# A change to a kernel

A Trainium2 kernel in Tile for eight cores. Each change is traced through the code before it is run; then its result is given, and at the end why.

## The reference

~~~python
import jax, jax.numpy as jnp
from jax import lax
import numpy as np
D_MODEL = 1024
BATCH = 1
SEQ = 1024
DEPTH = 1
PLE_DIM = 256
HG_HEADS = 4
HG_DK = 128
HG_DV = 128
HG_KW = HG_HEADS * HG_DK
HG_VW = HG_HEADS * HG_DV
HG_CHUNK = 64
FOX_HEADS = 8
FOX_DH = 64
FOX_W = FOX_HEADS * FOX_DH
FOX_BLOCK = 128
D_FF = ((-(-8 * D_MODEL // 3) + 255) // 256) * 256
EPS = 1e-6
OFF_HG_Q = 0
OFF_HG_F = OFF_HG_Q + HG_KW
OFF_HG_I = OFF_HG_F + HG_KW
OFF_HG_G = OFF_HG_I + HG_VW
OFF_FOX_Q = OFF_HG_G + HG_VW
OFF_FOX_K = OFF_FOX_Q + FOX_W
OFF_FOX_V = OFF_FOX_K + FOX_W
OFF_FOX_F = OFF_FOX_V + FOX_W
OFF_GATE = OFF_FOX_F + FOX_HEADS
IN_COLS = OFF_GATE + 2 * D_MODEL
kernel_name = "hgrn2_fox_gated_hybrid"
def rms_norm(x, g):
    xf = x.astype(jnp.float32)
    y = xf * lax.rsqrt(jnp.mean(xf * xf, axis=-1, keepdims=True) + EPS)
    return (y * g.astype(jnp.float32)).astype(x.dtype)
def hgrn2_mixer(q, f_logit, i, g, lb, o_gain):
    B, S, _ = q.shape
    f32 = jnp.float32
    qf = jax.nn.silu(q.astype(f32))
    fg = lb + (1.0 - lb) * jax.nn.sigmoid(f_logit.astype(f32))
    kf = 1.0 - fg
    logf = jnp.log(fg)
    vf = i.astype(f32)
    n = S // HG_CHUNK
    def to_chunks(t, d):
        return t.reshape(B, n, HG_CHUNK, HG_HEADS, d).transpose(1, 0, 3, 2, 4)
    qc = to_chunks(qf, HG_DK)
    kc = to_chunks(kf, HG_DK)
    vc = to_chunks(vf, HG_DV)
    bc = jnp.cumsum(to_chunks(logf, HG_DK), axis=3)
    causal = jnp.tril(jnp.ones((HG_CHUNK, HG_CHUNK), dtype=bool))[:, :, None]
    def step(state, xs):
        qt, kt, vt, bt = xs
        inter = jnp.einsum('bhtc,bhcv->bhtv', qt * jnp.exp(bt), state)
        diff = bt[:, :, :, None, :] - bt[:, :, None, :, :]
        decay = jnp.exp(jnp.where(causal, diff, -jnp.inf))
        scores = jnp.einsum('bhtc,bhsc,bhtsc->bhts', qt, kt, decay)
        intra = jnp.einsum('bhts,bhsv->bhtv', scores, vt)
        b_last = bt[:, :, -1:, :]
        new_state = (jnp.exp(b_last[:, :, 0, :])[..., None] * state
                     + jnp.einsum('bhsc,bhsv->bhcv', kt * jnp.exp(b_last - bt), vt))
        return new_state, inter + intra
    s0 = jnp.zeros((B, HG_HEADS, HG_DK, HG_DV), f32)
    _, o = lax.scan(step, s0, (qc, kc, vc, bc))
    o = o.transpose(1, 0, 3, 2, 4).reshape(B, S, HG_HEADS, HG_DV)
    o = rms_norm(o, o_gain).reshape(B, S, HG_VW)
    o = o * jax.nn.silu(g.astype(f32))
    return o.astype(q.dtype)
def forgetting_attention(q, k, v, f_logit, f_bias, q_gain, k_gain):
    B, S, _ = q.shape
    f32 = jnp.float32
    def heads(t):
        return t.reshape(B, S, FOX_HEADS, FOX_DH).transpose(0, 2, 1, 3)
    qh = rms_norm(heads(q), q_gain).astype(f32)
    kh = rms_norm(heads(k), k_gain).astype(f32)
    vh = heads(v)
    logf = jax.nn.log_sigmoid(f_logit.astype(f32) + f_bias.astype(f32))
    c = jnp.cumsum(logf, axis=1).transpose(0, 2, 1)
    scale = FOX_DH ** -0.5
    outs = []
    for blk in range(S // FOX_BLOCK):
        t0 = blk * FOX_BLOCK
        t1 = t0 + FOX_BLOCK
        s = jnp.einsum('bhtd,bhsd->bhts', qh[:, :, t0:t1], kh[:, :, :t1]) * scale
        s = s + c[:, :, t0:t1, None] - c[:, :, None, :t1]
        mask = (t0 + jnp.arange(FOX_BLOCK))[:, None] >= jnp.arange(t1)[None, :]
        s = jnp.where(mask, s, -jnp.inf)
        pr = jax.nn.softmax(s, axis=-1).astype(vh.dtype)
        outs.append(jnp.einsum('bhts,bhsd->bhtd', pr, vh[:, :, :t1]))
    o = jnp.concatenate(outs, axis=2)
    return o.transpose(0, 2, 1, 3).reshape(B, S, FOX_W)
def setup_float32(seed: int = 0) -> dict:
    key = jax.random.key(0)
    ks = jax.random.split(key, 24)
    f32 = jnp.float32
    def w(k, shape, fan_in):
        return jax.random.normal(k, shape, f32) * (fan_in ** -0.5)
    def gain(k, shape):
        return 1.0 + 0.02 * jax.random.normal(k, shape, f32)
    return {
        "x": jax.random.normal(ks[0], (BATCH, SEQ, D_MODEL), f32),
        "p": jax.random.normal(ks[1], (DEPTH, BATCH, SEQ, PLE_DIM), f32),
        "norm_mix_g": gain(ks[2], (DEPTH, D_MODEL)),
        "w_in": w(ks[3], (DEPTH, D_MODEL, IN_COLS), D_MODEL),
        "hg_lb_logits": 0.1 * jax.random.normal(ks[4], (DEPTH + 1, HG_KW), f32),
        "hg_onorm_g": gain(ks[5], (DEPTH, HG_DV)),
        "fox_f_bias": jax.random.uniform(ks[6], (DEPTH, FOX_HEADS), f32, minval=1.0, maxval=4.0),
        "fox_q_norm_g": gain(ks[7], (DEPTH, FOX_DH)),
        "fox_k_norm_g": gain(ks[8], (DEPTH, FOX_DH)),
        "w_branch_a": w(ks[9], (DEPTH, HG_VW, D_MODEL), HG_VW),
        "w_branch_b": w(ks[10], (DEPTH, FOX_W, D_MODEL), FOX_W),
        "w_out": w(ks[11], (DEPTH, D_MODEL, D_MODEL), D_MODEL),
        "norm_ffn_g": gain(ks[12], (DEPTH, D_MODEL)),
        "w_ffn_gate": w(ks[13], (DEPTH, D_MODEL, D_FF), D_MODEL),
        "w_ffn_up": w(ks[14], (DEPTH, D_MODEL, D_FF), D_MODEL),
        "w_ffn_down": w(ks[15], (DEPTH, D_FF, D_MODEL), D_FF),
        "norm_ple_g": gain(ks[16], (DEPTH, D_MODEL)),
        "w_ple_gate": w(ks[17], (DEPTH, D_MODEL, D_MODEL), D_MODEL),
        "w_ple_proj": w(ks[18], (DEPTH, PLE_DIM, D_MODEL), PLE_DIM),
    }
def reference_float32(x, p, norm_mix_g, w_in, hg_lb_logits, hg_onorm_g, fox_f_bias, fox_q_norm_g,
              fox_k_norm_g, w_branch_a, w_branch_b, w_out, norm_ffn_g, w_ffn_gate, w_ffn_up,
              w_ffn_down, norm_ple_g, w_ple_gate, w_ple_proj):
    lower_bounds = jnp.cumsum(jax.nn.softmax(hg_lb_logits.astype(jnp.float32), axis=0), axis=0)
    for layer in range(DEPTH):
        h = rms_norm(x, norm_mix_g[layer])
        z = h @ w_in[layer]
        y_a = hgrn2_mixer(z[..., OFF_HG_Q:OFF_HG_F], z[..., OFF_HG_F:OFF_HG_I],
                          z[..., OFF_HG_I:OFF_HG_G], z[..., OFF_HG_G:OFF_FOX_Q],
                          lower_bounds[layer], hg_onorm_g[layer])
        y_b = forgetting_attention(z[..., OFF_FOX_Q:OFF_FOX_K], z[..., OFF_FOX_K:OFF_FOX_V],
                                   z[..., OFF_FOX_V:OFF_FOX_F], z[..., OFF_FOX_F:OFF_GATE],
                                   fox_f_bias[layer], fox_q_norm_g[layer], fox_k_norm_g[layer])
        gate_a = jax.nn.sigmoid(z[..., OFF_GATE:OFF_GATE + D_MODEL])
        gate_b = jax.nn.sigmoid(z[..., OFF_GATE + D_MODEL:IN_COLS])
        merged = gate_a * (y_a @ w_branch_a[layer]) + gate_b * (y_b @ w_branch_b[layer])
        x = x + merged @ w_out[layer]
        hf = rms_norm(x, norm_ffn_g[layer])
        x = x + (jax.nn.silu(hf @ w_ffn_gate[layer]) * (hf @ w_ffn_up[layer])) @ w_ffn_down[layer]
        hp = rms_norm(x, norm_ple_g[layer])
        x = x + jax.nn.sigmoid(hp @ w_ple_gate[layer]) * (p[layer] @ w_ple_proj[layer])
    return x
_drawn_inputs = setup_float32
def setup_float32(seed=0):
    import zlib
    import numpy as np
    out = dict(_drawn_inputs(seed))
    spreads = {}
    factors = {'norm_mix_g': 5.052,
     'hg_lb_logits': 8.0,
     'hg_onorm_g': 7.57,
     'fox_q_norm_g': 8.0,
     'fox_k_norm_g': 8.0,
     'norm_ffn_g': 14.751,
     'norm_ple_g': 200.0,
     'w_ple_gate': 22.848,
     'p': 8.0,
     'w_ple_proj': 8.0}
    for name, (base, spread) in spreads.items():
        noise = np.random.default_rng([zlib.crc32(name.encode()), seed]).standard_normal(out[name].shape)
        drawn = base * np.exp(spread * noise) if base else spread * noise
        out[name] = __import__('jax').numpy.asarray(drawn.astype(out[name].dtype))
    for name, factor in factors.items():
        out[name] = (out[name] * factor).astype(out[name].dtype)
    return out
def setup_inputs():
    return {k: jnp.asarray(v).astype(jnp.bfloat16) for k, v in setup_float32(0).items()}
def reference(**inputs):
    out = reference_float32(**{k: v.astype(jnp.float32) for k, v in inputs.items()})
    return jax.tree.map(lambda v: v.astype(jnp.bfloat16), out)
~~~

## The kernel

This version passes the check below. Parts that the changes do not touch are left out, as marked.

~~~python
import numpy as np
import ml_dtypes
import concourse.bass as bass
import concourse.tile as tile
from concourse import mybir
from concourse.replica_groups import PhysicalAddress, get_dma_mask_from_physical, logical_to_physical_core_id
BF = mybir.dt.bfloat16
FH = mybir.dt.float16
F32 = mybir.dt.float32
U8 = mybir.dt.uint8
AF = mybir.ActivationFunctionType
ALU = mybir.AluOpType
AX = mybir.AxisListType
EPS = 1e-6
def input_shard_spec():
    return {}
def _tables():
    i = np.arange(128)
    s, t = i[:, None], i[None, :]
    neg = -1e30
    idn = np.eye(128, dtype=np.float32)
    mask_n = np.where(t > s, neg, 0.0)
# ... lines 23 to 32 left out
def kernel(tc, ins, outs):
    nc = tc.nc
    V, S, P, T = nc.vector, nc.scalar, nc.gpsimd, nc.tensor
# ... lines 36 to 40 left out
    D = bass.ds
# ... lines 42 to 46 left out
    with st:
        const = st.enter_context(tc.tile_pool(name="const", bufs=1))
        ring = st.enter_context(tc.tile_pool(name="ring", bufs=10))
        ps = st.enter_context(tc.tile_pool(name="ps", bufs=1, space=bass.MemoryType.PSUM))
        mix = ExitStack()
        mx = mix.enter_context(tc.tile_pool(name="mix", bufs=1, side="right"))
        early = ExitStack()
        ea = early.enter_context(tc.tile_pool(name="early", bufs=1))
        def psm():
            return ps.tile([128, 512], F32, name="m", tag="m", bufs=5)
        def pst(dt=FH):
            return ps.tile([128, 8, 128], dt, name="t", tag="t", bufs=2)
        bfc = const.tile([128, 384], BF, name="bfc")
        fhc = const.tile([128, 128], FH, name="fhc")
        f32c = const.tile([128, 256], F32, name="f32c")
        u8c = const.tile([128, 256], U8, name="u8c")
        halfc = const.tile([128, 1], F32, name="halfc")
        gainr = const.tile([26, 128], BF, name="gainr")
        gain = const.tile([128, 26], F32, name="gain")
        xo = const.tile([128, 1024], BF, name="xo")
        po = const.tile([128, 256], BF, name="po")
        fqg = const.tile([128, 64], BF, name="fqg")
        fkg = const.tile([128, 64], BF, name="fkg")
        gg = const.tile([128, 64], F32, name="gg")
        fb = const.tile([128, 1], BF, name="fb")
        ong = const.tile([128, 128], BF, name="ong")
        idb, idh = bfc[:, 0:128], fhc[:, :]
        nhalf = const.tile([128, 8], F32, name="nhalf")
        zc = const.tile([128, 1], F32, name="zc")
        V.memset(nhalf[:], -0.5)
        V.memset(zc[:], 0.0)
        epsc = const.tile([128, 1], F32, name="epsc")
        V.memset(epsc[:], EPS)
        wraw = ea.tile([128, 8, 706], BF, name="wraw")
        wv = w_in.rearrange("(k p) c -> p k c", p=128)
        V.memset(wraw[:, :, 321:322], 0.0)
        xs = [ea.tile([128, 1024], BF, name="xt", tag="xt", bufs=8) for _ in range(8)]
        def load_x(i):
            base = (half if i < 4 else oth) * 512 + (i % 4) * 128
            nc.sync.dma_start(out=xs[i][:], in_=x[D(base, 128), :])
        def load_w(eng, o, src, n):
            eng.dma_start(out=wraw[:, :, o : o + n], in_=wv[:, :, D(src, n)])
        sp = nc.sync
        S.dma_start(out=bfc[:], in_=bfc_d[:, :])
        load_x(0)
        S.dma_start(out=gainr[0:8, :], in_=ins["norm_mix_g"][0].rearrange("(k p) -> k p", p=128))
        S.dma_start(out=gainr[24:26, :], in_=ins["hg_lb_logits"][:, D(head * 128, 128)])
# ... lines 94 to 114 left out
        pay_a = const.tile([128, 8, 128], FH, name="pay_a")
        pay_b = const.tile([128, 8, 64], FH, name="pay_b")
        rcv_a = const.tile([128, 8, 128], FH, name="rcv_a")
        rcv_b = const.tile([128, 8, 64], FH, name="rcv_b")
        sga = const.tile([128, 2048], FH, name="sga")
        pp = const.tile([128, 1024], FH, name="pp")
        hg = const.tile([128, 8, 128], FH, name="hg")
        P.memset(pay_a[:], 0.0)
        def wtile(pieces, pool=None, after=None):
            t = (pool or ring).tile([128, 8, 512], BF, name="w", tag="w")
            if after is not None:
                P.tensor_copy(t[0:1, 0, 0:512:256], after)
            for dst, src in pieces(t):
                nc.sync.dma_start(out=dst, in_=src)
            return t
        kp = lambda ap: ap.rearrange("(k p) c -> p k c", p=128)
        def w_gu(n, pool=None, after=None):
            return wtile(lambda t: [(t[:, :, 0:256], kp(ins["w_ffn_gate"][0][:, n * 256 : n * 256 + 256])), (t[:, :, 256:512], kp(ins["w_ffn_up"][0][:, n * 256 : n * 256 + 256]))], pool, after)
        def w_dn(n, pool=None, after=None):
            m = 4 if n < 5 else 2
            return wtile(lambda t: [(t[:].rearrange("p (k a) c -> p k (a c)", a=2)[:, 0:m, :], kp(ins["w_ffn_down"][0][n * 512 : n * 512 + m * 128, :]))], pool, after)
        def w_gate(n):
            return wtile(lambda t: [(t[:], kp(w_in[:, 3592 + n * 512 : 4104 + n * 512]))])
# ... lines 138 to 147 left out
        wgu, wdn = {}, {}
        wgu[0] = w_gu(0)
        V.tensor_copy(fhc[:], bfc[:, 0:128])
        wsc = mx.tile([128, 8, 706], FH, name="wsc")
        def scale_w(a, b, ks=range(8), act=()):
            for k in ks:
                if k in act:
                    S.activation(wsc[:, k, a:b], wraw[:, k, a:b], AF.Copy, scale=gain[:, k : k + 1])
                else:
                    V.tensor_scalar(wsc[:, k, a:b], wraw[:, k, a:b], gain[:, k : k + 1], None, ALU.mult)
        hT = mx.tile([128, 8, 1024], FH, name="hT")
        qx = mx.tile([128, 8, 64], FH, name="qx")
        kx = mx.tile([128, 8, 64], FH, name="kx")
        vv = mx.tile([128, 8, 192], FH, name="vv")
        vf = mx.tile([128, 8, 65], FH, name="vf")
        gs = mx.tile([128, 4, 128], FH, name="gs")
        lgl = mx.tile([128, 8], F32, name="lgl")
        qT = mx.tile([67, 1024], FH, name="qT")
        kT = mx.tile([67, 1024], FH, name="kT")
        ss = mx.tile([128, 8], F32, name="ss")
        rs = mx.tile([128, 8], F32, name="rs")
        rq = mx.tile([128, 8, 2], F32, name="rq")
        def stat(i):
            S.activation(pp[:], xs[i][:], AF.Square, scale=1.0 / 32, accum_out=ss[:, i : i + 1])
            P.tensor_scalar(rs[:, i : i + 1], ss[:, i : i + 1], EPS, None, ALU.add)
            P.tensor_tensor(out=rs[:, i : i + 1], in0=rs[:, i : i + 1], in1=nhalf[:, 0:1], op=ALU.pow)
        def norm_x(i):
            xn = ea.tile([128, 1024], FH, name="xn", tag="xn", bufs=3)
            V.tensor_scalar(xn[:], xs[i][:], rs[:, i : i + 1], None, ALU.mult)
            return xn
        def norm_t(xn):
            tp = pst()
            for k in range(8):
                T.transpose(tp[:, k, :], xn[:, k * 128 : (k + 1) * 128], idh)
            return tp
        def norm_e(i, tp, evac):
            evac(hT[:, :, i * 128 : (i + 1) * 128], tp[:])
        def proj_mm(i, pa=None, a=0, b=321):
            pa = pa or psm()
            for k in range(8):
                T.matmul(pa[:, a:b], hT[:, k, i * 128 : (i + 1) * 128], wsc[:, k, a:b], start=(k == 0), stop=(k == 7))
            return pa
        def proj_sq(i, pa):
            for h in range(2):
                j2 = mx.tile([128, 64], FH, name="j2", tag="j2", bufs=2)
                S.activation(j2[:], pa[:, h * 64 : h * 64 + 64], AF.Square, scale=0.125, accum_out=rq[:, i, h : h + 1])
        def proj_rq(i):
            S.activation(rq[:, i, :], rq[:, i, :], AF.Ln, bias=epsc[:])
            S.activation(rq[:, i, :], rq[:, i, :], AF.Exp, scale=-0.5)
        def proj_v(i, pa):
            S.copy(vv[:, i, :], pa[:, 128:320])
        def proj_lgl(i, pa):
            V.tensor_scalar(lgl[:, i : i + 1], pa[:, 320:321], fb[:], None, ALU.add)
        def proj_qk(i, pa):
            if i < 6:
                proj_lgl(i, pa)
            V.scalar_tensor_tensor(qx[:, i, :], pa[:, 0:64], rq[:, i, 0:1], gg[:], ALU.mult, ALU.mult)
            V.tensor_scalar(kx[:, i, :], pa[:, 64:128], rq[:, i, 1:2], None, ALU.mult)
        def proj_rq_pool(i):
            P.tensor_scalar(rq[:, i, :], rq[:, i, :], EPS, None, ALU.add)
            P.tensor_tensor(out=rq[:, i, :], in0=rq[:, i, :], in1=nhalf[:, 0:2], op=ALU.pow)
        def proj_gs_a(i, pa):
            S.activation(gs[:, i, :], pa[:, 322:450], AF.Sigmoid)
        def proj_gs_m(i, pa):
            V.tensor_tensor(out=gs[:, i, :], in0=gs[:, i, :], in1=pa[:, 322:450], op=ALU.mult)
        kx3 = mx.tile([128, 8, 3], FH, name="kx3")
        lg = mx.tile([128, 8], F32, name="lg")
        la = mx.tile([128, 8], F32, name="la")
        le = mx.tile([128, 8], F32, name="le")
        ncs = mx.tile([128, 8], F32, name="ncs")
        P.memset(kx3[:, :, 0:1], 1.0)
        P.memset(le[:, 0:1], 0.0)
        def c_in():
            V.tensor_copy(lg[:, D(half * 4, 4)], lgl[:, 0:4])
            V.tensor_copy(lg[:, D(oth * 4, 4)], lgl[:, 4:8])
            V.tensor_scalar(la[:], lg[:], -1.0, None, ALU.mult)
            V.tensor_tensor(out=la[:], in0=la[:], in1=lg[:], op=ALU.max)
            V.tensor_scalar(lg[:], lg[:], 0.0, None, ALU.min)
        def c_ls():
            S.activation(la[:], la[:], AF.Exp, scale=-1.0)
            S.activation(la[:], la[:], AF.Ln, bias=1.0)
            V.tensor_tensor(out=lg[:], in0=lg[:], in1=la[:], op=ALU.subtract)
            V.tensor_tensor_scan(le[:, 1:8], lg[:, 0:7], zc[:].to_broadcast([128, 7]), 0.0, ALU.add, ALU.add)
        def c_sum():
            pc = psm()
            T.matmul(pc[:, 0:8], f32c[:, 0:128], lg[:], start=True, stop=False)
            T.matmul(pc[:, 0:8], f32c[:, 128:256], le[:], start=False, stop=True)
            V.tensor_scalar(ncs[:], pc[:, 0:8], -1.0, None, ALU.mult)
            V.tensor_copy(kx3[:, :, 1], ncs[:])
            V.tensor_tensor(out=kx3[:, :, 2], in0=ncs[:], in1=kx3[:, :, 1], op=ALU.subtract)
        def fox_t(lh):
            o = half if lh == 0 else oth
            tp = pst()
            for i in range(4):
                T.transpose(tp[0:64, i, :], qx[:, lh * 4 + i, :], idh)
                T.transpose(tp[0:64, 4 + i, :], kx[:, lh * 4 + i, :], idh)
            V.tensor_copy(qT[0:64, D(o * 512, 512)].rearrange("p (i t) -> p i t", i=4), tp[0:64, 0:4, :])
            V.tensor_copy(kT[0:64, D(o * 512, 512)].rearrange("p (i t) -> p i t", i=4), tp[0:64, 4:8, :])
            P.tensor_copy(vf[:, D(o * 4, 4), 0:64], vv[:, lh * 4 : lh * 4 + 4, 0:64])
        lb = const.tile([128, 2], F32, name="lb")
        ldif = const.tile([128, 1], F32, name="ldif")
        noml = const.tile([128, 1], F32, name="noml")
        Bo = mx.tile([128, 513], F32, name="Bo")
        B2 = mx.tile([128, 513], F32, name="B2")
        ko = mx.tile([128, 512], FH, name="ko")
        ke = mx.tile([128, 512], FH, name="ke")
        sg = mx.tile([128, 512], F32, name="sg")
        sq = mx.tile([128, 512], FH, name="sq")
        qs = mx.tile([128, 512], FH, name="qs")
        qe = mx.tile([128, 512], FH, name="qe")
        qh = sq
        k2 = mx.tile([128, 512], FH, name="k2")
        dec = mx.tile([128, 4], F32, name="dec")
        kn = mx.tile([128, 4, 128], FH, name="kn")
        kn2 = mx.tile([128, 3, 128], FH, name="kn2")
        Ss = [mx.tile([128, 128], F32, name="S%d" % j) for j in range(3)]
        Sb = [mx.tile([128, 128], BF, name="Sb%d" % j) for j in range(4)]
        X = {w: mx.tile([128, 512], FH, name="X%d" % w) for w in (64, 32, 16, 8)}
        qd = mx.tile([128, 512], BF, name="qd")
        kd = mx.tile([128, 512], BF, name="kd")
        zt = mx.tile([128, 128], FH, name="zt")
# ... lines 269 to 273 left out
        def dtile():
            return mx.tile([128, 512], F32, name="d", tag="d", bufs=5)
        def win(ap, w):
            return ap.rearrange("p (n w) -> p n w", w=w)
        Bt = Bo[:, 1:513]
        def diff(eng, w, first):
            d = dtile()
            eng.tensor_tensor(out=win(d[:], w), in0=win(Bt, w), in1=Bo[:, first:513:w].unsqueeze(2).to_broadcast([128, 512 // w, w]) if first else Bo[:, 0:512:w].unsqueeze(2).to_broadcast([128, 512 // w, w]), op=ALU.subtract)
            return d
        def H_in(a):
            pz = psm()
            for k in range(8):
                T.matmul(pz[:], wsc[:, k, a : a + 128], hT[:, k, 0:512], start=(k == 0), stop=(k == 7))
            return pz
        def H_scan():
            S.preload_act_table_set("natural_log_exp_and_others")
            S.activation(Bo[:, 1:513], sg[:], AF.Ln, scale=lb[:, 1:2], bias=lb[:, 0:1])
            V.tensor_tensor_scan(Bo[:, 1:513], Bo[:, 1:513], zc[:].to_broadcast([128, 512]), 0.0, ALU.add, ALU.add)
        def H_inter_q():
            d = diff(P, 128, 0)
            S.activation(qe[:], d[:], AF.Exp)
        def H_inter_k():
            d = diff(P, 128, 128)
            S.activation(k2[:, 0:384], d[:, 0:384], AF.Exp, scale=-1.0)
            P.tensor_tensor(out=k2[:, 0:384], in0=k2[:, 0:384], in1=ko[:, 0:384], op=ALU.mult)
        def H_kv_a():
            tp = pst()
            for j in range(3):
                T.transpose(tp[:, j, :], k2[:, j * 128 : (j + 1) * 128], idh)
            return tp
        def H_kv_a_ev(tp):
            S.copy(kn2[:], tp[:, 0:3, :])
        def H_kv_b():
            skv = psm()
            for j in range(3):
                T.matmul(skv[:, j * 128 : (j + 1) * 128], kn2[:, j, :], vv[:, j, 64:192], start=True, stop=True)
            V.tensor_copy(Ss[0][:], skv[:, 0:128])
            P.tensor_copy(Sb[1][:], Ss[0][:])
            for j in range(2):
                V.scalar_tensor_tensor(Ss[j + 1][:], Ss[j][:], dec[:, j + 1 : j + 2], skv[:, (j + 1) * 128 : (j + 2) * 128], ALU.mult, ALU.add)
                P.tensor_copy(Sb[j + 2][:], Ss[j + 1][:])
        def H_qh():
            S.activation(qh[:], Bt, AF.Exp)
            P.tensor_tensor(out=qh[:], in0=qh[:], in1=qs[:], op=ALU.mult)
        def H_level(w, eng, mul=V):
            H_level_exp(w, diff(eng, 2 * w, w), mul)
        def H_level_exp(w, d, mul):
            e3 = win(X[w][:], 2 * w)
            S.activation(e3[:, :, 0:w], win(d[:], 2 * w)[:, :, 0:w], AF.Exp, scale=-1.0)
            S.activation(e3[:, :, w : 2 * w], win(d[:], 2 * w)[:, :, w : 2 * w], AF.Exp)
            mul.tensor_tensor(out=e3[:, :, 0:w], in0=e3[:, :, 0:w], in1=win(ko[:], 2 * w)[:, :, 0:w], op=ALU.mult)
            mul.tensor_tensor(out=e3[:, :, w : 2 * w], in0=e3[:, :, w : 2 * w], in1=win(qs[:], 2 * w)[:, :, w : 2 * w], op=ALU.mult)
        def H_diag_exp(d):
            S.activation(qd[:], d[:], AF.Exp)
            S.activation(kd[:], d[:], AF.Exp, scale=-1.0)
        def gate_mm(n, k0, k1, pz=None):
            if pz is None:
                pz = ps.tile([128, 512], F32, name="g", tag="g", bufs=1)
            for k in range(k0, k1):
                T.matmul(pz[:], hg[:, k, :], wgate[n][:, k, :], start=(k == 0), stop=(k == 7))
            return pz
        def gate(n):
            pz = gate_mm(n, 0, 8)
            S.copy(sga[:, n * 512 : n * 512 + 512], pz[:])
        poT = const.tile([128, 2, 128], BF, name="poT")
        def p_proj_a():
            tp = pst(BF)
            for k in range(2):
                T.transpose(tp[:, k, :], po[:, k * 128 : k * 128 + 128], idb)
            S.copy(poT[:], tp[:, 0:2, :])
        def p_proj_b(n):
            wppv = wpp[:].rearrange("p a b -> p (a b)")
            pz = psm()
            for k in range(2):
                T.matmul(pz[:], poT[:, k, :], wppv[:, k * 1024 + n * 512 : k * 1024 + n * 512 + 512], start=(k == 0), stop=(k == 1))
            return pz
        def p_proj_c(n, pz):
            S.activation(pp[:, n * 512 : n * 512 + 512], pz[:], AF.Copy, scale=0.5)
        ET = mybir.EngineType
# ... lines 353 to 359 left out
        tp = norm_t(norm_x(0))
# ... lines 361 to 364 left out
        tp = norm_t(norm_x(1))
        stat(2)
        V.tensor_tensor(out=gg[:], in0=fqg[:], in1=fkg[:], op=ALU.mult)
# ... lines 368 to 373 left out
        tp = norm_t(xn2)
# ... lines 375 to 380 left out
        tp = norm_t(xn3)
# ... lines 382 to 393 left out
        tp = norm_t(xn4)
# ... lines 395 to 416 left out
        tp = norm_t(xn5)
        xn6 = norm_x(6)
        gps = ps.tile([128, 26], BF, name="gg", tag="g", bufs=1)
        T.transpose(gps[:], gainr[:], bfc[0:26, 0:26])
        V.tensor_copy(gain[:, 8:26], gps[:, 8:26])
        V.tensor_tensor(out=ldif[:], in0=gain[:, 24:25], in1=gain[:, 25:26], op=ALU.subtract)
# ... lines 423 to 432 left out
        P.tensor_tensor(out=gs[:], in0=gs[:], in1=ong[:].unsqueeze(1).to_broadcast([128, 4, 128]), op=ALU.mult)
        V.tensor_tensor(out=hg[:], in0=hT[:, :, D(head * 128, 128)], in1=gain[:, 0:8].unsqueeze(2).to_broadcast([128, 8, 128]), op=ALU.mult)
        tp = norm_t(xn6)
# ... lines 436 to 438 left out
        tp = norm_t(xn7)
        norm_e(7, tp, V.tensor_copy)
        H_scan()
        V.tensor_tensor(out=qs[:], in0=sq[:], in1=pzq[:], op=ALU.mult)
        fox_t(0)
        dq, dk, d64, d16 = diff(P, 128, 0), diff(P, 128, 128), diff(P, 128, 64), diff(P, 32, 16)
# ... lines 445 to 449 left out
        d32 = diff(V, 64, 32)
# ... lines 451 to 460 left out
        P.tensor_tensor(out=k2[:, 0:384], in0=k2[:, 0:384], in1=ko[:, 0:384], op=ALU.mult)
        V.tensor_tensor(out=qe[:], in0=qe[:], in1=qs[:], op=ALU.mult)
        proj_lgl(6, pa6)
        dd = diff(P, 8, 4)
        pa = proj_mm(7)
        proj_lgl(7, pa)
# ... lines 467 to 472 left out
        V.tensor_tensor(out=dec[:], in0=Bo[:, 128:513:128], in1=Bo[:, 0:512:128], op=ALU.subtract)
        S.activation(dec[:], dec[:], AF.Exp)
        H_level_exp(64, d64, P)
        d8 = diff(P, 16, 8)
        early.close()
        ringb = st.enter_context(tc.tile_pool(name="ringb", bufs=3, reuse_waits="tile"))
        lt = mix.enter_context(tc.tile_pool(name="late", bufs=1, side="right", reuse_waits="tile"))
        wgu[1] = w_gu(1)
        wdn[0] = w_dn(0)
        wgu[2] = w_gu(2, ringb)
        sc = lt.tile([128, 512], FH, name="sc")
        def H_scores_a():
            pA = ps.tile([128, 512], F32, name="g", tag="g", bufs=1)
            T.matmul(pA[:], zt[:], qs[:], start=True, stop=False, skip_group_check=True)
            for j in range(4):
                for w in (64, 32, 16):
                    for i in range(64 // w):
                        a = 2 * w * i
                        kk = j * 128 + a
                        T.matmul(pA[a : a + w, kk + w : kk + 2 * w], X[w][:, kk : kk + w], X[w][:, kk + w : kk + 2 * w], start=False, stop=True, skip_group_check=True)
            S.copy(sc[:], pA[:])
        def H_scores_d(l, r):
            pX = psm()
            for j in range(4):
                c = slice(j * 128, (j + 1) * 128)
                T.matmul(pX[:, c], l[:, c], r[:, c], start=True, stop=True)
            return pX
        def H_merge(k, pX):
            v4 = lambda ap: ap.rearrange("p (j t) -> p j t", j=4)
            V.copy_predicated(v4(sc[:]), u8c[:, 128 * k : 128 * k + 128].unsqueeze(1).to_broadcast([128, 4, 128]), v4(pX[:]))
        ya = k2
        def H_out_mm():
            po_ = ps.tile([128, 512], F32, name="g", tag="g", bufs=1)
            for j in range(4):
                c = slice(j * 128, (j + 1) * 128)
                T.matmul(po_[:, c], sc[:, c], vv[:, j, 64:192], start=True, stop=False)
                if j:
                    T.matmul(po_[:, c], qe[:, c], Sb[j][:], start=False, stop=False)
                T.matmul(po_[:, c], qh[:, c], Sb[0][:], start=False, stop=True)
            return po_
        def H_out_sq(po_):
            sso = lt.tile([128, 4], F32, name="sso")
            for j in range(4):
                junk = lt.tile([128, 128], FH, name="junk", tag="junk", bufs=2)
                S.activation(junk[:, 0:128], po_[:, j * 128 : (j + 1) * 128], AF.Square, scale=128 ** -0.5, accum_out=sso[:, j : j + 1])
            S.activation(sso[:], sso[:], AF.Ln, bias=epsc[:])
            S.activation(sso[:], sso[:], AF.Exp, scale=-0.5)
            return sso
        def H_fin(po_, sso):
            tp = pst()
            for j in range(4):
                c = slice(j * 128, (j + 1) * 128)
                V.scalar_tensor_tensor(ya[:, c], po_[:, c], sso[:, j : j + 1], gs[:, j, :], ALU.mult, ALU.mult)
                T.transpose(tp[:, j, :], ya[:, j * 128 : (j + 1) * 128], idh)
            V.tensor_copy(pay_a[:, D(half * 4, 4), :], tp[:, 0:4, :])
        mm = lt.tile([128, 8, 2], F32, name="mm")
        nm = lt.tile([128, 8], FH, name="nm")
        def F_max(i, b):
            n = (i + 1) * 128
            c0, c1 = b * 512, min(n, b * 512 + 512)
            last = c1 == n
            sp_ = psm()
            T.matmul(sp_[:, 0 : c1 - c0], qT[:, i * 128 : n], kT[:, c0:c1], start=True, stop=not last)
            if last:
                T.matmul(sp_[:, c1 - c0 - 128 : c1 - c0], idb, bfc[:, 128:256], start=False, stop=True)
            V.reduce_max(mm[:, i, b : b + 1], sp_[:, 0 : c1 - c0], AX.X)
        def F_neg(h):
            s4 = slice(h * 4, h * 4 + 4)
            if h:
                V.tensor_tensor(out=mm[:, s4, 0], in0=mm[:, s4, 0], in1=mm[:, s4, 1], op=ALU.max)
            V.tensor_scalar(nm[:, s4], mm[:, s4, 0], -1.0, None, ALU.mult)
        def F_mrow(h):
            tp = pst()
            for i in range(4):
                T.transpose(tp[64:65, i, :], nm[:, h * 4 + i : h * 4 + i + 1], idh)
            V.tensor_copy(qT[64:65, h * 512 : h * 512 + 512].rearrange("p (i t) -> p i t", i=4), tp[64:65, 0:4, :])
        pT = [lt.tile([128, 1024 - 128 * j], FH, name="pT%d" % j) for j in range(8)]
        def F_exp(h, j):
            t0, t1 = max(j * 128, h * 512), h * 512 + 512
            sp_ = psm()
            dg = t0 == j * 128
            T.matmul(sp_[:, 0 : t1 - t0], kT[:, j * 128 : j * 128 + 128], qT[:, t0:t1], start=True, stop=not dg)
            if dg:
                T.matmul(sp_[:, 0:128], idb, bfc[:, 256:384], start=False, stop=True)
            S.activation(pT[j][:, t0 - j * 128 : t1 - j * 128], sp_[:, 0 : t1 - t0], AF.Exp)
        def F_pv(i):
            ov = psm()
            for j in range(i + 1):
                T.matmul(ov[:, 0:65], pT[j][:, (i - j) * 128 : (i - j + 1) * 128], vf[:, j, :], start=(j == 0), stop=(j == i))
            rd = lt.tile([128, 1], F32, name="rd", tag="rd", bufs=3)
            V.reciprocal(rd[:], ov[:, 64:65])
            V.tensor_scalar(pay_b[:, i, :], ov[:, 0:64], rd[:], None, ALU.mult)
        xch = tc.collective(replica_groups=[list(range(8))], shared_outs=[rcv_a[:], rcv_b[:]], sems=2)
        cc = xch.__enter__()
        e2 = sg
        e2b = lt.tile([128, 512], FH, name="e2b")
        pf = psm()
        for k in range(8):
            T.matmul(pf[:], wsc[:, k, 578:706], hT[:, k, 512:1024], start=(k == 0), stop=(k == 7))
        proj_qk(7, pa)
        H_kv_a_ev(H_kv_a())
        pz0 = gate_mm(0, 0, 2)
        c_sum()
        fox_t(1)
        gate_mm(0, 2, 5, pz0)
        tp = pst()
        for i in range(8):
            T.transpose(tp[64:67, i, :], kx3[:, i, :], idh)
        S.copy(kT[64:67, 0:512].rearrange("p (i t) -> p i t", i=4), tp[64:67, 0:4])
        S.copy(kT[64:67, 512:1024].rearrange("p (i t) -> p i t", i=4), tp[64:67, 4:8])
        gate_mm(0, 5, 8, pz0)
        S.activation(e2[:], pf[:], AF.Abs)
        S.activation(e2[:], e2[:], AF.Exp, scale=-1.0)
        S.activation(e2[:], e2[:], AF.Ln, bias=1.0)
        S.copy(sga[:, 0:512], pz0[:])
        for i in range(4):
            F_max(i, 0)
        pz1 = gate_mm(1, 0, 2)
        H_level_exp(32, d32, P)
        H_level_exp(16, d16, P)
        F_neg(0)
        V.scalar_tensor_tensor(e2[:], pf[:], 0.0, e2[:], ALU.min, ALU.subtract)
        F_max(4, 0)
        gate_mm(1, 2, 4, pz1)
        F_mrow(0)
        F_max(4, 1)
        F_max(5, 0)
        gate_mm(1, 4, 8, pz1)
        S.activation(e2[:], e2[:], AF.Exp)
        S.activation(B2[:, 0:512], e2[:], AF.Ln, scale=lb[:, 1:2], bias=lb[:, 0:1])
        S.copy(sga[:, 512:1024], pz1[:])
        V.tensor_scalar(dd[:], dd[:], 80.0, -80.0, ALU.min, ALU.max)
        P.tensor_scalar(ke[:], e2[:], noml[:], lb[:, 1:2], ALU.mult, ALU.add)
        H_level_exp(8, d8, P)
        V.tensor_tensor_scan(B2[:, 0:512], B2[:, 0:512], zc[:].to_broadcast([128, 512]), 0.0, ALU.add, ALU.add)
        F_max(5, 1)
        pz2 = ps.tile([128, 512], F32, name="t2", tag="t", bufs=2)
        gate_mm(2, 0, 3, pz2)
        F_max(6, 0)
        H_diag_exp(dd)
        gate_mm(2, 3, 5, pz2)
        F_max(6, 1)
        S.activation(e2b[:], B2[:, 0:512], AF.Exp, scale=-1.0, bias=B2[:, 511:512])
        F_max(7, 0)
        P.tensor_tensor(out=qd[:], in0=qd[:], in1=qs[:], op=ALU.mult)
        P.tensor_tensor(out=kd[:], in0=kd[:], in1=ko[:], op=ALU.mult)
        S.activation(qh[:], Bt, AF.Exp)
        P.tensor_tensor(out=qh[:], in0=qh[:], in1=qs[:], op=ALU.mult)
        F_max(7, 1)
        F_exp(0, 0)
        F_exp(0, 1)
        H_scores_a()
        F_neg(1)
        V.tensor_tensor(out=ke[:], in0=ke[:], in1=e2b[:], op=ALU.mult)
        F_mrow(1)
        F_exp(0, 2)
        F_exp(0, 3)
        H_kv_b()
        pB = H_scores_d(X[8], X[8])
        H_merge(0, pB)
        F_exp(1, 0)
        F_exp(1, 1)
        gate_mm(2, 5, 8, pz2)
        S.copy(sga[:, 1024:1536], pz2[:])
        pC = H_scores_d(kd, qd)
        H_merge(1, pC)
        tp = pst()
        for j in range(4):
            T.transpose(tp[:, j, :], ke[:, j * 128 : (j + 1) * 128], idh)
        V.tensor_copy(kn[:], tp[:, 0:4, :])
        F_exp(1, 2)
        sp = psm()
        for j in range(4):
            T.matmul(sp[:, 0:128], kn[:, j, :], vv[:, 4 + j, 64:192], start=(j == 0), stop=(j == 3))
# ... lines 647 to 649 left out
        for i in range(2):
            F_pv(i)
        sso = H_out_sq(po_)
        for j in range(4, 8):
            F_exp(1, j)
        for i in range(2, 4):
            F_pv(i)
        H_fin(po_, sso)
        cc.remote_dma_broadcast_einops(rcv_a[:], pay_a[:], remote_sem=cc.sems[0], rearrange="R p S f -> S p R f")
        for i in range(4, 8):
            F_pv(i)
        cc.remote_dma_broadcast_einops(rcv_b[:], pay_b[:], remote_sem=cc.sems[1], rearrange="R p S f -> S p R f")
        wgu[3] = w_gu(3, ringb, pay_b[0:1, 7, 0:2])
        wdn[1] = w_dn(1, ringb, pay_b[0:1, 7, 0:2])
        p_proj_a()
        pz3 = gate_mm(3, 0, 8, psm())
        tc.keep_in_program_order(S.preload_act_table_set("silu_and_others"))
        S.activation(sga[:, 0:1536], sga[:, 0:1536], AF.Tanh, scale=0.5)
        S.activation(sga[:, 1536:2048], pz3[:], AF.Tanh, scale=0.5)
        cc.wait_inc(cc.sems[0], 16, acquire=[rcv_a[:]])
        cc.wait_inc(cc.sems[1], 16, acquire=[rcv_b[:]])
        xch.__exit__(None, None, None)
        mix.close()
        dn = st.enter_context(tc.tile_pool(name="dense", bufs=1, side="right", reuse_waits="tile"))
        ring2 = st.enter_context(tc.tile_pool(name="ring2", bufs=4, side="right", reuse_waits="tile"))
        wgu[4] = w_gu(4, None, rcv_b[0:1, 0, 0:2])
        wgu[5] = w_gu(5)
        wdn[2] = w_dn(2)
        wgu[6] = w_gu(6, ring2)
        wgu[7] = w_gu(7, ring2)
        wdn[3] = w_dn(3, ring2)
        wgu[8] = w_gu(8, ring2)
        wgu[9] = w_gu(9)
        wdn[4] = w_dn(4)
        wgu[10] = w_gu(10)
        wdn[5] = w_dn(5)
        wple = [wtile(lambda t, n=n: [(t[:], kp(ins["w_ple_gate"][0][:, n * 512 : n * 512 + 512]))]) for n in range(2)]
        yT = dn.tile([128, 8, 128], FH, name="yT")
        def get_a():
            V.tensor_copy(yT[:, 0:4, :], rcv_a[:, D(half * 4, 4), :])
        def get_b():
            tp = pst()
            for a in range(4):
                T.transpose(tp[:, a, :], rcv_b[:, 2 * a : 2 * a + 2, :].rearrange("p h d -> p (h d)"), idh)
            S.copy(yT[:, 4:8, :], tp[:, 0:4, :])
        mg = dn.tile([128, 1024], FH, name="mg")
        mt = [dn.tile([128, 512], FH, name="mt%d" % n) for n in range(4)]
        def branch(b, n):
            wb = wbr[b][:].rearrange("p (k a) c -> p k (a c)", a=2)
            pu = psm()
            for k in range(4):
                T.matmul(pu[:], yT[:, 4 * b + k, :], wb[:, k, n * 512 : n * 512 + 512], start=(k == 0), stop=(k == 3))
            return pu
        def gated(b, n, pu):
            o = b * 1024 + n * 512
            V.scalar_tensor_tensor(mt[2 * b + n][:], sga[:, o : o + 512], 1.0, pu[:], ALU.add, ALU.mult)
# ... lines 706 to 715 left out
        mgT = dn.tile([128, 8, 128], FH, name="mgT")
        def flip(src, hh):
            tp = pst()
            for k in range(4):
                T.transpose(tp[:, k, :], src[:, (hh * 4 + k) * 128 : (hh * 4 + k + 1) * 128], idh)
            return tp
        pz1 = [psm(), psm()]
        def w_out_mm(kh, n):
            for k in range(kh * 4, kh * 4 + 4):
                T.matmul(pz1[n][:], mgT[:, k, :], wout[n][:, k, :], start=(k == 0), stop=(k == 7))
        tp = flip(mg, 0)
# ... lines 727 to 730 left out
        tp = flip(mg, 1)
# ... lines 732 to 734 left out
        x1 = dn.tile([128, 1024], FH, name="x1")
        hfT = dn.tile([128, 8, 128], BF, name="hfT")
        def x1_half(n):
            c = slice(n * 512, n * 512 + 512)
            V.scalar_tensor_tensor(x1[:, c], pz1[n][:], 0.5, xo[:, c], ALU.mult, ALU.add)
        def hf_half(n, tp):
            V.tensor_tensor(out=hfT[:, 4 * n : 4 * n + 4, :], in0=tp[:, 0:4, :], in1=gain[:, 8 + 4 * n : 12 + 4 * n].unsqueeze(2).to_broadcast([128, 4, 128]), op=ALU.mult)
        def gu_mm(n, pz, k0, k1):
            for k in range(k0, k1):
                T.matmul(pz[:], hfT[:, k, :], wgu[n][:, k, :], start=(k == 0), stop=(k == 7))
# ... lines 745 to 751 left out
        tp = flip(x1, 1)
        hf_half(1, tp)
        gu_mm(1, pg[1], 0, 4)
        def rstd_of(xf, name, f=1.0, parts=2):
            s_ = dn.tile([128, 2], F32, name=name)
            r_ = dn.tile([128, 1], F32, name=name + "r")
            j_ = dn.tile([128, 1024], FH, name="junk2", tag="junk2", bufs=1)
# ... lines 759 to 761 left out
            if parts == 2:
                P.tensor_scalar(r_[:], s_[:, 0:1], s_[:, 1:2], EPS * f * f, ALU.add, ALU.add)
            else:
                P.tensor_scalar(r_[:], s_[:, 0:1], EPS * f * f, None, ALU.add)
            P.tensor_tensor(out=r_[:], in0=r_[:], in1=nhalf[:, 0:1], op=ALU.pow)
            return r_
        r1 = rstd_of(x1, "r1", parts=1)
        hid = dn.tile([128, 2816], BF, name="hid")
        hidT = dn.tile([128, 22, 128], BF, name="hidT")
        pd = [psm(), psm()]
        def down(m, cols=(0, 1)):
            wv_ = wdn[m][:].rearrange("p (k a) c -> p k (a c)", a=2)
            for k in range(m * 4, min(22, m * 4 + 4)):
                for n in cols:
                    T.matmul(pd[n][:], hidT[:, k, :], wv_[:, k % 4, n * 512 : n * 512 + 512], start=(k == 0), stop=(k == 21))
        def hid_t(n):
            tp = pst(BF)
            for q in range(2):
                T.transpose(tp[:, q, :], hid[:, n * 256 + q * 128 : n * 256 + q * 128 + 128], idb)
            V.tensor_copy(hidT[:, 2 * n : 2 * n + 2, :], tp[:, 0:2, :])
        def scale_ple(j, k0, k1):
            for k in range(k0, k1):
                V.tensor_scalar(wple[j][:].bitcast(FH)[:, k, :], wple[j][:, k, :], gain[:, 16 + k : 17 + k], None, ALU.mult)
        for n in range(11):
            pz = pg[n] if n < 2 else psm()
            gu_mm(n, pz, 4 if n < 2 else 0, 8)
            if n == 2:
                hid_t(0)
            if n >= 2:
                hid_t(n - 1)
            sl = dn.tile([128, 256], F32, name="sl", tag="sl", bufs=3)
            S.activation(sl[:], pz[:, 0:256], AF.Silu, scale=r1[:])
            V.scalar_tensor_tensor(hid[:, n * 256 : n * 256 + 256], pz[:, 256:512], r1[:], sl[:], ALU.mult, ALU.mult)
            if n in (3, 5, 7):
                down((n - 3) // 2)
            if n == 9:
                scale_ple(0, 0, 4)
        x2 = dn.tile([128, 1024], FH, name="x2")
        hpT = dn.tile([128, 8, 128], FH, name="hpT")
        def x2_half(n):
            c = slice(n * 512, n * 512 + 512)
            V.tensor_tensor(out=x2[:, c], in0=pd[n][:], in1=x1[:, c], op=ALU.add)
        def hp_half(n, ev):
            tp = pst()
            for k in range(4):
                T.transpose(tp[:, k, :], x2[:, (n * 4 + k) * 128 : (n * 4 + k + 1) * 128], idh)
            ev(hpT[:, 4 * n : 4 * n + 4, :], tp[:, 0:4, :])
        pq = {}
        def ple_mm(n, k0, k1):
            if k0 == 0:
                pq[n] = psm()
            for k in range(k0, k1):
                T.matmul(pq[n][:, 0:256], hpT[:, k, :], wple[n // 2][:].bitcast(FH)[:, k, (n % 2) * 256 : (n % 2) * 256 + 256], start=(k == 0), stop=(k == 7))
        down(3, (0,))
        hid_t(10)
        scale_ple(0, 4, 8)
        down(4, (0,))
        down(5, (0,))
        x2_half(0)
        scale_ple(1, 0, 8)
        down(3, (1,))
        s2 = dn.tile([128, 3], F32, name="s2")
        s3 = dn.tile([128, 1], F32, name="s3")
        r2 = dn.tile([128, 1], F32, name="r2")
        j2_ = dn.tile([128, 1024], FH, name="junk3")
        def sq2(n, a, b):
            S.activation(j2_[:, a:b], x2[:, a:b], AF.Square, scale=1.0 / 16, accum_out=s2[:, n : n + 1])
        sq2(0, 0, 512)
        V.tensor_scalar(s3[:], s2[:, 0:1], EPS * 4, None, ALU.add)
        down(4, (1,))
        hp_half(0, S.copy)
        down(5, (1,))
        for n in range(2):
            c = slice(n * 256, n * 256 + 256)
# ... lines 836 to 838 left out
        V.scalar_tensor_tensor(r2[:], s2[:, 1:2], s2[:, 2:3], s3[:], ALU.add, ALU.add)
        P.tensor_tensor(out=r2[:], in0=r2[:], in1=nhalf[:, 0:1], op=ALU.pow)
        ple_mm(0, 0, 4)
        hp_half(1, V.tensor_copy)
        ple_mm(1, 0, 4)
        def eight(mask):
            out_mask = 0
            while out_mask.bit_count() < 8:
                out_mask |= mask & -mask
                mask &= mask - 1
            return out_mask
        oo = dn.tile([128, 1024], BF, name="oo")
        og = [ring.tile([128, 8, 512], BF, name="w", tag="w") for n in range(2)]
        ogq = [og[n // 2][:, :, (n % 2) * 256 : (n % 2) * 256 + 256] for n in range(4)]
        with tc.collective(replica_groups=[list(range(8))], shared_outs=[og[0][:], og[1][:]], sems=4) as cc:
            for n in range(4):
                c = slice(n * 256, n * 256 + 256)
                ple_mm(n, 4 if n < 2 else 0, 8)
                pz = pq[n]
                sl = dn.tile([128, 256], FH, name="sl2", tag="sl2", bufs=4)
                S.activation(sl[:], pz[:, 0:256], AF.Tanh, scale=r2[:])
                V.scalar_tensor_tensor(sl[:], sl[:], 1.0, pp[:, c], ALU.add, ALU.mult)
                V.tensor_tensor(out=oo[:, c], in0=sl[:], in1=x2[:, c], op=ALU.add)
# ... lines 862 to 881 left out
~~~

## The check

Each version is built for the chip and then run in the instruction-level simulator with its race detector on. The run must end, and the outputs must be finite and agree with the reference within bounds. A version can fail by a data race, a semaphore race, a deadlock, NaN or inf, wrong values, a read of memory that it has not written, or a refusal by the build. The simulator fills memory that was never written with NaN and refuses most reads of bytes that still belong to an earlier tile. Tile gives a tile its slot at its first write; tiles of one tag take their slots in the order in which the code first writes them, while other ready work may be reordered; a deadlock over slots is found when the kernel is built. The race detector takes semaphore waits and drains, with what follows from them, as order. Queue order serves between TensorE's matmuls and transposes, except in the row-tile case below; on another engine it does not order a compute instruction's write after an earlier compute instruction's read, whatever the distance. It also counts as data races, when nothing orders them, two engines on one PSUM bank and 32-partition quadrant, reads included; two matmuls from different row tiles of one tiling mode into one bank and quadrant; and two Pool instructions in which different Q7 cores both read or both write the same 16 partitions, the cores being counted from each operand's start partition. A wait on an engine's compute instruction covers its earlier compute instructions. Most reads of SBUF or PSUM bytes last written under another tensor's name are refused, padding included.

## Change 1, to the kernel above

~~~diff
--- before.py
+++ after.py
@@ -480,9 +480,10 @@
         wgu[1] = w_gu(1)
         wdn[0] = w_dn(0)
         wgu[2] = w_gu(2, ringb)
+        wgu[3] = w_gu(3, ringb)
         sc = lt.tile([128, 512], FH, name="sc")
         def H_scores_a():
-            pA = ps.tile([128, 512], F32, name="g", tag="g", bufs=1)
+            pA = psm()
             T.matmul(pA[:], zt[:], qs[:], start=True, stop=False, skip_group_check=True)
             for j in range(4):
                 for w in (64, 32, 16):
@@ -570,49 +571,52 @@
         for k in range(8):
             T.matmul(pf[:], wsc[:, k, 578:706], hT[:, k, 512:1024], start=(k == 0), stop=(k == 7))
         proj_qk(7, pa)
+        V.tensor_scalar(dd[:], dd[:], 80.0, -80.0, ALU.min, ALU.max)
         H_kv_a_ev(H_kv_a())
         pz0 = gate_mm(0, 0, 2)
         c_sum()
         fox_t(1)
-        gate_mm(0, 2, 5, pz0)
+        S.activation(e2[:], pf[:], AF.Abs)
+        S.activation(e2[:], e2[:], AF.Exp, scale=-1.0)
+        S.activation(e2[:], e2[:], AF.Ln, bias=1.0)
         tp = pst()
         for i in range(8):
             T.transpose(tp[64:67, i, :], kx3[:, i, :], idh)
-        S.copy(kT[64:67, 0:512].rearrange("p (i t) -> p i t", i=4), tp[64:67, 0:4])
-        S.copy(kT[64:67, 512:1024].rearrange("p (i t) -> p i t", i=4), tp[64:67, 4:8])
+        for h in range(2):
+            V.tensor_copy(kT[64:67, h * 512 : h * 512 + 512].rearrange("p (i t) -> p i t", i=4), tp[64:67, 4 * h : 4 * h + 4])
+        gate_mm(0, 2, 5, pz0)
+        F_max(0, 0)
+        F_max(1, 0)
         gate_mm(0, 5, 8, pz0)
-        S.activation(e2[:], pf[:], AF.Abs)
-        S.activation(e2[:], e2[:], AF.Exp, scale=-1.0)
-        S.activation(e2[:], e2[:], AF.Ln, bias=1.0)
+        F_max(2, 0)
+        F_max(3, 0)
+        H_level_exp(32, d32, P)
         S.copy(sga[:, 0:512], pz0[:])
-        for i in range(4):
-            F_max(i, 0)
+        H_level_exp(16, d16, P)
         pz1 = gate_mm(1, 0, 2)
-        H_level_exp(32, d32, P)
-        H_level_exp(16, d16, P)
         F_neg(0)
         V.scalar_tensor_tensor(e2[:], pf[:], 0.0, e2[:], ALU.min, ALU.subtract)
         F_max(4, 0)
+        S.activation(e2[:], e2[:], AF.Exp)
+        S.activation(B2[:, 0:512], e2[:], AF.Ln, scale=lb[:, 1:2], bias=lb[:, 0:1])
         gate_mm(1, 2, 4, pz1)
         F_mrow(0)
         F_max(4, 1)
         F_max(5, 0)
         gate_mm(1, 4, 8, pz1)
-        S.activation(e2[:], e2[:], AF.Exp)
-        S.activation(B2[:, 0:512], e2[:], AF.Ln, scale=lb[:, 1:2], bias=lb[:, 0:1])
-        S.copy(sga[:, 512:1024], pz1[:])
-        V.tensor_scalar(dd[:], dd[:], 80.0, -80.0, ALU.min, ALU.max)
         P.tensor_scalar(ke[:], e2[:], noml[:], lb[:, 1:2], ALU.mult, ALU.add)
         H_level_exp(8, d8, P)
+        F_max(5, 1)
         V.tensor_tensor_scan(B2[:, 0:512], B2[:, 0:512], zc[:].to_broadcast([128, 512]), 0.0, ALU.add, ALU.add)
-        F_max(5, 1)
+        H_diag_exp(dd)
+        S.copy(sga[:, 512:1024], pz1[:])
         pz2 = ps.tile([128, 512], F32, name="t2", tag="t", bufs=2)
         gate_mm(2, 0, 3, pz2)
         F_max(6, 0)
-        H_diag_exp(dd)
-        gate_mm(2, 3, 5, pz2)
+        H_scores_a()
         F_max(6, 1)
         S.activation(e2b[:], B2[:, 0:512], AF.Exp, scale=-1.0, bias=B2[:, 511:512])
+        gate_mm(2, 3, 5, pz2)
         F_max(7, 0)
         P.tensor_tensor(out=qd[:], in0=qd[:], in1=qs[:], op=ALU.mult)
         P.tensor_tensor(out=kd[:], in0=kd[:], in1=ko[:], op=ALU.mult)
@@ -621,25 +625,24 @@
         F_max(7, 1)
         F_exp(0, 0)
         F_exp(0, 1)
-        H_scores_a()
+        gate_mm(2, 5, 8, pz2)
         F_neg(1)
         V.tensor_tensor(out=ke[:], in0=ke[:], in1=e2b[:], op=ALU.mult)
+        S.copy(sga[:, 1024:1536], pz2[:])
         F_mrow(1)
         F_exp(0, 2)
         F_exp(0, 3)
         H_kv_b()
-        pB = H_scores_d(X[8], X[8])
-        H_merge(0, pB)
         F_exp(1, 0)
         F_exp(1, 1)
-        gate_mm(2, 5, 8, pz2)
-        S.copy(sga[:, 1024:1536], pz2[:])
-        pC = H_scores_d(kd, qd)
-        H_merge(1, pC)
         tp = pst()
         for j in range(4):
             T.transpose(tp[:, j, :], ke[:, j * 128 : (j + 1) * 128], idh)
         V.tensor_copy(kn[:], tp[:, 0:4, :])
+        pB = H_scores_d(X[8], X[8])
+        pC = H_scores_d(kd, qd)
+        H_merge(0, pB)
+        H_merge(1, pC)
         F_exp(1, 2)
         sp = psm()
         for j in range(4):
@@ -652,20 +655,18 @@
         sso = H_out_sq(po_)
         for j in range(4, 8):
             F_exp(1, j)
-        for i in range(2, 4):
-            F_pv(i)
+        p_proj_a()
+        pz3 = gate_mm(3, 0, 8, psm())
+        S.copy(sga[:, 1536:2048], pz3[:])
         H_fin(po_, sso)
         cc.remote_dma_broadcast_einops(rcv_a[:], pay_a[:], remote_sem=cc.sems[0], rearrange="R p S f -> S p R f")
-        for i in range(4, 8):
+        for i in range(2, 8):
             F_pv(i)
         cc.remote_dma_broadcast_einops(rcv_b[:], pay_b[:], remote_sem=cc.sems[1], rearrange="R p S f -> S p R f")
-        wgu[3] = w_gu(3, ringb, pay_b[0:1, 7, 0:2])
         wdn[1] = w_dn(1, ringb, pay_b[0:1, 7, 0:2])
-        p_proj_a()
-        pz3 = gate_mm(3, 0, 8, psm())
         tc.keep_in_program_order(S.preload_act_table_set("silu_and_others"))
-        S.activation(sga[:, 0:1536], sga[:, 0:1536], AF.Tanh, scale=0.5)
-        S.activation(sga[:, 1536:2048], pz3[:], AF.Tanh, scale=0.5)
+        for n in range(2):
+            S.activation(sga[:, n * 1024 : n * 1024 + 1024], sga[:, n * 1024 : n * 1024 + 1024], AF.Tanh, scale=0.5)
         cc.wait_inc(cc.sems[0], 16, acquire=[rcv_a[:]])
         cc.wait_inc(cc.sems[1], 16, acquire=[rcv_b[:]])
         xch.__exit__(None, None, None)
@@ -779,8 +780,8 @@
             for q in range(2):
                 T.transpose(tp[:, q, :], hid[:, n * 256 + q * 128 : n * 256 + q * 128 + 128], idb)
             V.tensor_copy(hidT[:, 2 * n : 2 * n + 2, :], tp[:, 0:2, :])
-        def scale_ple(j, k0, k1):
-            for k in range(k0, k1):
+        def scale_ple(j):
+            for k in range(8):
                 V.tensor_scalar(wple[j][:].bitcast(FH)[:, k, :], wple[j][:, k, :], gain[:, 16 + k : 17 + k], None, ALU.mult)
         for n in range(11):
             pz = pg[n] if n < 2 else psm()
@@ -794,18 +795,19 @@
             V.scalar_tensor_tensor(hid[:, n * 256 : n * 256 + 256], pz[:, 256:512], r1[:], sl[:], ALU.mult, ALU.mult)
             if n in (3, 5, 7):
                 down((n - 3) // 2)
-            if n == 9:
-                scale_ple(0, 0, 4)
         x2 = dn.tile([128, 1024], FH, name="x2")
         hpT = dn.tile([128, 8, 128], FH, name="hpT")
         def x2_half(n):
             c = slice(n * 512, n * 512 + 512)
             V.tensor_tensor(out=x2[:, c], in0=pd[n][:], in1=x1[:, c], op=ALU.add)
-        def hp_half(n, ev):
+        def hp_half(n):
             tp = pst()
             for k in range(4):
                 T.transpose(tp[:, k, :], x2[:, (n * 4 + k) * 128 : (n * 4 + k + 1) * 128], idh)
-            ev(hpT[:, 4 * n : 4 * n + 4, :], tp[:, 0:4, :])
+            if n:
+                V.tensor_copy(hpT[:, 4:8, :], tp[:, 0:4, :])
+            else:
+                S.copy(hpT[:, 0:4, :], tp[:, 0:4, :])
         pq = {}
         def ple_mm(n, k0, k1):
             if k0 == 0:
@@ -814,11 +816,11 @@
                 T.matmul(pq[n][:, 0:256], hpT[:, k, :], wple[n // 2][:].bitcast(FH)[:, k, (n % 2) * 256 : (n % 2) * 256 + 256], start=(k == 0), stop=(k == 7))
         down(3, (0,))
         hid_t(10)
-        scale_ple(0, 4, 8)
+        scale_ple(0)
         down(4, (0,))
         down(5, (0,))
         x2_half(0)
-        scale_ple(1, 0, 8)
+        scale_ple(1)
         down(3, (1,))
         s2 = dn.tile([128, 3], F32, name="s2")
         s3 = dn.tile([128, 1], F32, name="s3")
@@ -829,7 +831,7 @@
         sq2(0, 0, 512)
         V.tensor_scalar(s3[:], s2[:, 0:1], EPS * 4, None, ALU.add)
         down(4, (1,))
-        hp_half(0, S.copy)
+        hp_half(0)
         down(5, (1,))
         for n in range(2):
             c = slice(n * 256, n * 256 + 256)
@@ -839,7 +841,7 @@
         V.scalar_tensor_tensor(r2[:], s2[:, 1:2], s2[:, 2:3], s3[:], ALU.add, ALU.add)
         P.tensor_tensor(out=r2[:], in0=r2[:], in1=nhalf[:, 0:1], op=ALU.pow)
         ple_mm(0, 0, 4)
-        hp_half(1, V.tensor_copy)
+        hp_half(1)
         ple_mm(1, 0, 4)
         def eight(mask):
             out_mask = 0
~~~

### Trace

1. The hunks, in order.
 - `wgu[3] = w_gu(3, ringb)` moves up and loses its `after` copy. It touches pool `ringb`, tag "w", 3 slots.
 - `H_scores_a` takes `pA` from `psm()` (tag "m", 5 banks) instead of tag "g" (1 bank).
 - In the middle block the `dd` clamp, the `e2` chain, `F_max(0..3)`, `H_diag_exp`, `H_scores_a` and the gate pieces move. The kT rows 64:67 copy goes from ScalarE to VectorE.
 - `gate_mm(2, 5, 8)` and its copy, `pB`/`pC` and the merges move.
 - `p_proj_a` and `gate_mm(3)` move before `H_fin`; `pz3` is copied raw into `sga[:, 1536:2048]`. `F_pv(2..3)` moves behind the first send, and the Tanh is split into two 1024 halves.
 - `scale_ple` covers all 8 k per call, and `hp_half` chooses its own engine.

2. ringb. Its tiles in first-write order become wgu[2], wgu[3], wdn[1]: three tiles in three slots, so none waits for another. Does the early write of wgu[3] land on live bytes of `early`? That pool holds wraw, xs and xn. Their last printed readers are `scale_w`, `stat`, `norm_x` and `norm_t(xn7)`, all written before `early.close()`; wgu[2] goes into the same region at the same point. The pool waits per tile, so the DMAs wait for those readers. Size is unchanged: 3 × 8 × 512 × 2 = 24576 bytes per partition.

3. Does dropping `after` remove a needed wait? `P.tensor_copy(t[0:1, 0, 0:512:256], after)` only wrote two elements (columns 0 and 256), which the two DMAs then overwrote. It delayed the load and carried no data. In written order wgu[3] stands behind wdn[0], which may wait for a `ring` slot. Such a slot is freed by matmuls such as gate 0, and these need nothing from wgu[3]. No cycle there.

4. Tag "g". Before, from pz0 on: pz0, pz1, pA, po_. After, from pz0 on: pz0, pz1, po_. pz0 ends with `S.copy(sga[:, 0:512], pz0[:])`, written before `pz1 = gate_mm(1, 0, 2)`. pz1 ends with its copy before `pz2`. `H_out_mm` presumably sits in the left-out lines 647 to 649. One bank serves all three in turn.

5. Tag "m". From `pf` on: pf, pc, F_max(0), (1), (2), (3), (4,0), and so on. pf is held until `V.scalar_tensor_tensor(e2[:], pf[:], ...)`; pa is finished by `proj_qk(7, pa)`. So four banks cycle through pc and the F_max tiles, each ended by one VectorE read. Could that VectorE instruction wait on something behind it? It needs Abs, Exp and Ln, which now stand early on ScalarE and need only pf. Closed. In the middle, pA stands between F_max(6,0) and F_max(6,1) and ends with `S.copy(sc[:], pA[:])`. Near the end pB and pC are both open while two merges drain them, then F_exp(1,2) and `sp`: at most about four live tiles.

6. Tag "t", 2 banks. Order: H_kv_a, fox_t(1), kx3, F_mrow(0), pz2, F_mrow(1), ke, p_proj_a, H_fin. pz2 is open over three gate pieces, and its copy now comes before F_mrow(1). Its k pieces are 0..2, 3..4, 5..7, with start at k = 0 and stop at k = 7; gates 0 and 1 are likewise complete (0-1, 2-4, 5-7 and 0-1, 2-3, 4-7). No more than two tiles are needed at once.

7. H_scores_a earlier: are its inputs written? X[64] comes from `H_level_exp(64, d64, P)` before early.close. X[32] and X[16] are now written before pz1, qs before fox_t(0). zt's fill is in left-out lines and is not moved. The first matmul writes 128 partitions × 512 columns with start=True. The Trainium skill's PSUM page says this clears the whole bank's bits on the written quadrants and then overwrites, so whichever "m" bank is drawn, the later start=False products add to fresh values. Output starts for w = 16 are a = 0, 32, 64, 96; for w = 32, a = 0, 64; for w = 64, a = 0. All are quadrant starts. Operands span 128 rows, so no row tile differs.

8. kT rows. The new VectorE copy for h = 0 reads tp[64:67, 0:4] ([3, 4, 128]) and writes kT[64:67, 0:512]; h = 1 takes 4:8 and 512:1024. It has one PSUM input and an SBUF fp16 output, both from partition 64: legal. It comes after all eight transposes and before F_max(0, 0). kx3 is complete after c_sum, and both halves of kT 0:64 after fox_t(1).

9. Attention order. F_neg(0) reads mm[:, 0:4, 0]; F_max(0) to F_max(3) are all above it. F_mrow(0) then overwrites qT row 64, columns 0:512, after those reads in program order, and Tile adds the wait. F_max(4..7) read qT columns 512 and up; all eight of their calls stand before F_neg(1). F_exp(0, 0) and (0, 1) before F_mrow(1) use only columns 0:512. F_exp(1, ·) comes after it.

10. dd and ke. `dd = diff(P, 8, 4)` is written before the moved clamp; the clamp precedes `H_diag_exp(dd)`, whose qd/kd are multiplied on Pool afterwards. e2: Abs, Exp, Ln, STT, Exp, then B2's Ln and ke both read it; the scan follows the Ln, and e2b reads B2 after the scan. `ke *= e2b` precedes the ke transposes. Is sc filled before the merges? The copy is well above, and merges 0 and 1 keep their order.

11. Exchange. H_fin fills pay_a before its send. `F_pv(0..1)` and `F_pv(2..7)` fill all eight pay_b blocks before theirs; F_exp(1, 4..7) stands before F_pv(4). `wdn[1]` still reads pay_b after the F_pv calls. Sends, semaphores 0 and 1 and the waits of 16 keep their order, so no increment can meet another wait.

12. Gate 3 now passes through fp16 before Tanh with scale 0.5, as gates 0 to 2 do; rounding is small. The halves 0:1024 and 1024:2048 cover all four 512 blocks, each written earlier. poT is still written before p_proj_b could use it.

13. Tail. scale_ple(0) scales k 0..7 once after hid_t(10), and scale_ple(1) once: 16 scalings, as 4 + 4 + 8 before. Both precede ple_mm(0, 0, 4). hp_half(0) writes 0:4 on ScalarE and hp_half(1) writes 4:8 on VectorE, as before.

14. Weighing: no fault found. The riskiest access is pA in a shared "m" bank, closed by its full-bank start=True matmul and the immediate `S.copy(sc[:], pA[:])`. Next is the early wgu[3] load, closed by the third ringb slot. The left-out lines leave a small residue. The forecast is a pass.

Verdict before the run: it passes the check (chance of passing: 90 in 100).

### Result

The version passed the check.

## Why change 1 passed

A near version produced NaN or inf:

~~~text
concourse.bass_interp.WorkerFailure: Worker process crashed during simulation: 1 (exit code 1), 2 (exit code 1), 3 (exit code 1), 4 (exit code 1), 5 (exit code 1), 6 (exit code 1), 7 (exit code 1), 8 (exit code 1)
Worker 1 raised bass_rust.NonfiniteError: the PE array's copy of I-1511's weights has 552 nonfinite elements, 3.369140625%
(The other workers' errors are in this exception's `raised`, and on stderr.)
~~~

From that version to this one:

~~~diff
--- before.py
+++ after.py
@@ -782,5 +782,5 @@
             V.tensor_copy(hidT[:, 2 * n : 2 * n + 2, :], tp[:, 0:2, :])
         def scale_ple(j):
-            for k in range(4, 8):
+            for k in range(8):
                 V.tensor_scalar(wple[j][:].bitcast(FH)[:, k, :], wple[j][:, k, :], gain[:, 16 + k : 17 + k], None, ALU.mult)
         for n in range(11):
@@ -808,6 +808,5 @@
                 V.tensor_copy(hpT[:, 4:8, :], tp[:, 0:4, :])
             else:
-                for k in range(4):
-                    S.activation(hpT[:, k, :], tp[:, k, :], AF.Copy, scale=gain[:, 16 + k : 17 + k])
+                S.copy(hpT[:, 0:4, :], tp[:, 0:4, :])
         pq = {}
         def ple_mm(n, k0, k1):
@@ -815,5 +814,5 @@
                 pq[n] = psm()
             for k in range(k0, k1):
-                T.matmul(pq[n][:, 0:256], hpT[:, k, :], (wple[n // 2][:].bitcast(FH) if k >= 4 else wple[n // 2][:])[:, k, (n % 2) * 256 : (n % 2) * 256 + 256], start=(k == 0), stop=(k == 7))
+                T.matmul(pq[n][:, 0:256], hpT[:, k, :], wple[n // 2][:].bitcast(FH)[:, k, (n % 2) * 256 : (n % 2) * 256 + 256], start=(k == 0), stop=(k == 7))
         down(3, (0,))
         hid_t(10)
~~~

The near version broke where the PLE norm gain is applied. `setup_float32` multiplies `norm_ple_g` by 200 (it starts near 1), and `hpT` is fp16, whose largest finite value is 65504. An entry of `x2` above about 65504 / 200 ≈ 327 in magnitude becomes infinite once multiplied by the gain. Such entries are to be expected: with `norm_ffn_g` multiplied by 14.751, the gate and up products have a spread near 14.75, silu leaves about 14.75 / √2 ≈ 10.4 of the one, and the down projection gives `x2` a spread near 10.4 × 14.75 ≈ 154. By that estimate about 3 in 100 entries pass 327.

This version keeps the gain off the activations: `S.copy(hpT[:, 0:4, :], tp[:, 0:4, :])` moves plain `x2`, and `for k in range(8)` in `scale_ple` puts `gain[:, 16 + k : 17 + k]` on every block of the weights, whose entries are far smaller. `ple_mm` accordingly reads all eight blocks as fp16.

The near version scaled only blocks 4 to 7 of the weights and wrote blocks 0 to 3 as `S.activation(hpT[:, k, :], tp[:, k, :], AF.Copy, scale=gain[...])`. The algebra is the same; the range is not. The message names the PE array's weights: `hpT[:, k, :]` is the operand loaded there, 128 × 128 = 16384 elements, and 552 / 16384 = 3.369140625 %. It does not name the matmul, but the diff does: among the operands loaded as weights, only blocks 0 to 3 of `hpT` are written differently from the version that passed, so I-1511 is one of `ple_mm` with k below 4. The deciding rule is the fp16 range together with the factor in the reference code; the message confirms nonfinite weights.

On a chip. No chip run of this version is shown, and a pass in the simulator leaves that open.

The trace in hindsight. Step 13 stands nearest the case: it counts "16 scalings, as 4 + 4 + 8 before" and places both calls before `ple_mm(0, 0, 4)`, which recounts correctly. It settles that each weight block is scaled exactly once, but never asks whether the fp16 product fits, the question on which the near version failed. Step 14 names `pA` as the riskiest access; that shared bank did hold. The pass also settles the early load of `wgu[3]` in step 2. Step 3's slot freed by "matmuls such as gate 0" and step 4's place for `H_out_mm` rested on left-out lines.

To carry over. When a per-channel gain moves between the activations and the weights of a matmul, check the largest product against the range of the fp16 tile that stores it, using the reference's input factors, besides checking that each block is scaled once.
